# A change to a kernel

A Trainium2 kernel in Tile for eight cores. Each change is traced through the code before it is run; then its result is given, and at the end why.

## The inputs

From the reference program:

~~~python
D_MODEL = 1024
BATCH = 1
SEQ = 512
DEPTH = 1
NORM_EPS = 1e-6
RWKV_HEAD = 64
RWKV_HEADS = D_MODEL // RWKV_HEAD
RWKV_DIM = RWKV_HEADS * RWKV_HEAD
DECAY_LORA = 64
ICLR_LORA = 64
GATE_LORA = 160
GN_EPS = 64e-5
RWKV_SPLIT = (RWKV_DIM, RWKV_DIM, RWKV_DIM, DECAY_LORA, ICLR_LORA, GATE_LORA)
RWKV_COLS = sum(RWKV_SPLIT)
NSA_HEAD = 64
NSA_HEADS = D_MODEL // NSA_HEAD
NSA_GROUPS = 4
NSA_HPG = NSA_HEADS // NSA_GROUPS
NSA_KV = NSA_GROUPS * NSA_HEAD
CMP_BLOCK = 32
CMP_STRIDE = 16
CMP_HIDDEN = 128
SLC_BLOCK = 64
N_SELECT = 16
WINDOW = 512
Q_BLOCK = 128
NSA_SPLIT = (NSA_HEADS * NSA_HEAD,) + (NSA_KV,) * 6 + (3 * NSA_HEADS,)
NSA_COLS = sum(NSA_SPLIT)
GATE_COLS = 2 * D_MODEL
IN_COLS = RWKV_COLS + NSA_COLS + GATE_COLS
D_FF = ((8 * D_MODEL // 3 + 255) // 256) * 256
CONV_W = 3
NEG_INF = -1e30
TINY = 1e-30
FORCE = 1e9
kernel_name = "hybrid_rwkv7_nsa_convffn"
~~~

The reference program's inputs, by name, type and shape, before any split over the cores:

~~~text
x: bfloat16 [1, 512, 1024]
norm_mix_pre: bfloat16 [1, 1024]
norm_mix_post: bfloat16 [1, 1024]
norm_ffn_pre: bfloat16 [1, 1024]
norm_ffn_post: bfloat16 [1, 1024]
w_in: bfloat16 [1, 1024, 8016]
rwkv_mu: bfloat16 [1, 3360]
rwkv_w0: bfloat16 [1, 1024]
rwkv_w2: bfloat16 [1, 64, 1024]
rwkv_a0: bfloat16 [1, 1024]
rwkv_a2: bfloat16 [1, 64, 1024]
rwkv_g2: bfloat16 [1, 160, 1024]
rwkv_k_k: bfloat16 [1, 1024]
rwkv_k_a: bfloat16 [1, 1024]
rwkv_r_k: bfloat16 [1, 16, 64]
rwkv_ln_w: bfloat16 [1, 1024]
rwkv_ln_b: bfloat16 [1, 1024]
cmp_pos_k: bfloat16 [1, 32, 64]
cmp_w1_k: bfloat16 [1, 2048, 128]
cmp_w2_k: bfloat16 [1, 128, 64]
cmp_pos_v: bfloat16 [1, 32, 64]
cmp_w1_v: bfloat16 [1, 2048, 128]
cmp_w2_v: bfloat16 [1, 128, 64]
w_branch_rwkv: bfloat16 [1, 1024, 1024]
w_branch_nsa: bfloat16 [1, 1024, 1024]
w_out: bfloat16 [1, 1024, 1024]
ffn_up: bfloat16 [1, 1024, 5632]
ffn_conv_w: bfloat16 [1, 3, 5632]
ffn_conv_b: bfloat16 [1, 5632]
ffn_down: bfloat16 [1, 2816, 1024]
~~~

## The kernel

This version passes the check below. Parts that the changes do not touch are left out, as marked.

~~~python
import numpy as np
import ml_dtypes
import concourse.bass as bass
from concourse import mybir
BF = mybir.dt.bfloat16
F32 = mybir.dt.float32
AF = mybir.ActivationFunctionType
OP = mybir.AluOpType
AX = mybir.AxisListType
GROUPS = [list(range(8))]
P = 128
S = 512
D = 1024
DFF = 2816
RW = 3360
NSA0 = RW
GATE0 = RW + 2608
NCMP = 31
NEG = -1.0e30
DECAY_C = float(np.exp(-0.5) * 0.5)
FT = [(0, 128), (128, 128), (256, 96)]
def input_shard_spec():
# ... lines 23 to 52 left out
    lv = []
# ... lines 54 to 63 left out
    pair = (i128[:, None] % 32 == i128[None, :] % 32).astype(np.float32)
# ... lines 65 to 91 left out
FIFO = {"sums", "nm", "pbc", "pb", "PT", "osc", "ux", "sl", "st", "p_at", "p_pt", "p_po", "p_z", "p_up"}
class _Tl:
    def __init__(s, shape, dt, make, cls, cap, psum):
        s.shape, s.dt, s.make, s.cls, s.cap, s.psum = list(shape), dt, make, cls, cap, psum
        s.slot, s.obj = 0, None
        s.users, s.acc, s.seq, s.lastpe = [], [], 0, None
    def real(s):
        if s.obj is None:
            s.obj = s.make(s.shape, s.dt, s.slot)
        return s.obj
    def __getitem__(s, idx):
        return _Ap(s, ()).__getitem__(idx)
class _Ap:
    def __init__(s, tl, chain, reg=None, free=0):
        s.tl, s.chain, s.reg, s.free = tl, chain, reg, free
    def __getitem__(s, idx):
        if s.reg is not None:
            return _Ap(s.tl, s.chain + (("__getitem__", (idx,), {}),), s.reg, s.free)
        ix = idx if isinstance(idx, tuple) else (idx,)
        reg, free = [], 1
        for d, n in enumerate(s.tl.shape):
            i = ix[d] if d < len(ix) else slice(None)
            if isinstance(i, slice):
                a, b = i.start or 0, n if i.stop is None else i.stop
            else:
                a, b = i, i + 1
            reg.append((a, b))
            if d:
                free *= b - a
        return _Ap(s.tl, (("__getitem__", (idx,), {}),), tuple(reg), free)
    def _m(s, name, *a, **k):
        return _Ap(s.tl, s.chain + ((name, a, k),), s.reg, s.free)
    def rearrange(s, *a, **k):
        return s._m("rearrange", *a, **k)
    def unsqueeze(s, *a, **k):
        return s._m("unsqueeze", *a, **k)
    def to_broadcast(s, *a, **k):
        return s._m("to_broadcast", *a, **k)
    def real(s):
        r = s.tl.real()
        for name, a, k in s.chain:
            r = getattr(r, name)(*a, **k)
        return r
class _Op:
    __slots__ = ("eng", "emits", "dur", "lat", "preds", "succs", "tls", "prio", "end", "n", "left", "kb", "idx", "name", "kb2", "nm")
class _Sched:
    def brk(s):
        s.cut = True
    def __init__(s):
        s.ops, s.last_sp, s.tags, s.bias, s.cnt, s.cut = [], None, {}, 0.0, {}, False
    def add(s, eng, emit, dur, lat, reads, writes, kb=0, name=""):
        o = s.ops[-1] if s.ops and eng == "PE" and s.ops[-1].eng == "PE" else None
        if o is not None and (s.cut or o.dur > PE_MAX or o.kb is not writes[0].tl):
            o = None
        s.cut = False
        merged = o is not None
        if merged:
            o.emits.append(emit)
            o.dur += dur
        else:
            o = _Op()
            o.eng, o.emits, o.dur, o.lat, o.kb, o.name = eng, [emit], dur, lat, kb, name
            import sys as _s; f=_s._getframe(1)
            while f.f_code.co_name in ("call","add","coll"): f=f.f_back
            o.kb2=f.f_lineno
            o.preds, o.tls, o.idx, o.prio = {}, [], len(s.ops), s.bias
            if eng == "PE":
                o.kb, o.dur = writes[0].tl, dur + PE_SW
        def dep(p, same_ok):
            if p is not o:
                o.preds[p] = max(o.preds.get(p, 0.0), 0.0 if p.eng == eng and (same_ok or eng == "SP") else p.lat)
        for wr, aps in ((False, reads), (True, writes)):
            for ap in aps:
                tl = ap.tl
                if tl not in o.tls:
                    o.tls.append(tl)
                    if not tl.users and tl.cls is None and tl.make.tag is not None:
                        old = s.tags.get(tl.make.tag)
                        if old is not None:
                            for p in old.users:
                                dep(p, False)
                        s.tags[tl.make.tag] = tl
                    if not tl.users and tl.cls in FIFO:
                        tl.seq = s.cnt[tl.cls] = s.cnt.get(tl.cls, 0) + 1
                    tl.users.append(o)
                if tl.psum and wr and eng == "PE":
                    if tl.lastpe is not None:
                        dep(tl.lastpe, True)
                    tl.lastpe = o
                for p, reg, pw in tl.acc:
                    if not (wr or pw):
                        continue
                    if tl.psum and (p.eng == "PE") != (eng == "PE"):
                        hit = True
                    else:
                        hit = all(a < d and c < b for (a, b), (c, d) in zip(reg, ap.reg))
                    if hit:
                        dep(p, eng == "PE")
                if wr:
                    tl.acc = [x for x in tl.acc if not all(c <= a and b <= d for (a, b), (c, d) in zip(x[1], ap.reg))]
                tl.acc.append((o, ap.reg, wr))
        if eng == "SP":
            if s.last_sp is not None:
                o.preds.setdefault(s.last_sp, 0.0)
            s.last_sp = o
        o.n = len(o.preds)
        if not merged:
            s.ops.append(o)
        return o
    def run(s, caps, t0, total):
        ops = s.ops
        for o in ops:
            o.succs, o.end = [], None
        for o in ops:
            for p, l in o.preds.items():
                p.succs.append((o, l))
        for o in reversed(ops):
            m = 0.0
            for q, l in o.succs:
                m = max(m, l + q.prio)
            o.prio += m + o.dur
        engs = {}
        free = {}
        chan = t0
        live, nxt = {}, {}
        slots = {}
        ready = {o: t0 for o in ops}
        for o in ops:
            o.left = o.n
            engs.setdefault(o.eng, [])
            free[o.eng] = t0
            if o.n == 0:
                engs[o.eng].append(o)
        users_left = {}
        for o in ops:
            for tl in o.tls:
                users_left[tl] = users_left.get(tl, 0) + 1
        tl_end = {}
        started = set()
        order = []
        left = len(ops)
        def pool(tl):
            return "PSUM" if tl.psum else tl.cls
        def slot_time(o):
            t = 0.0
            for tl in o.tls:
                if tl.cls is None or tl in started:
                    continue
                if live.get(tl.cls, 0) >= tl.cap or (tl.seq and tl.seq != nxt.get(tl.cls, 0) + 1):
                    return None
                ps = slots.setdefault(pool(tl), [0.0] * (total if tl.psum else tl.cap))
                fr = [x for x in ps if x is not None]
                if not fr:
                    return None
                t = max(t, min(fr))
            return t
        while left:
            best = None
            for e, cand in engs.items():
                fe = free[e]
                starts = []
                for o in cand:
                    st = slot_time(o)
                    if st is None:
                        continue
                    starts.append((max(fe, ready[o], st), o))
                if not starts:
                    continue
                mn = min(x[0] for x in starts)
                st, o = max((x for x in starts if x[0] <= mn + 0.08), key=lambda x: (x[1].prio, -x[1].idx))
                if best is None or st < best[0]:
                    best = (st, o, e)
            if best is None:
                raise RuntimeError("schedule stuck: " + " ".join(c.name for v in engs.values() for c in v[:3]))
            st, o, e = best
            for tl in o.tls:
                if tl.cls is None or tl in started:
                    continue
                ps = slots[pool(tl)]
                cnd = [(x, i) for i, x in enumerate(ps) if x is not None]
                old = [c for c in cnd if c[0] <= st]
                x, i = max(old) if old and not tl.psum else min(cnd)
                ps[i] = None
                tl.slot = i
                live[tl.cls] = live.get(tl.cls, 0) + 1
                nxt[tl.cls] = nxt.get(tl.cls, 0) + 1
                started.add(tl)
            end = st + o.dur
            free[e] = end + (0.0 if e == "PE" else 0.025)
            if o.eng == "SP" and o.kb:
                chan = max(chan, st + 1.2) + o.kb / 180.0
                o.lat = chan + 0.6 - end
            o.end = end
            engs[e].remove(o)
            order.append((st, o))
            left -= 1
            for tl in o.tls:
                users_left[tl] -= 1
                tl_end[tl] = max(tl_end.get(tl, 0.0), end + 0.12)
                if tl.cls is not None and users_left[tl] == 0:
                    slots[pool(tl)][tl.slot] = tl_end[tl]
                    live[tl.cls] -= 1
            for q, l in o.succs:
                ready[q] = max(ready[q], end + (o.lat if o.eng == "SP" and o.kb and q.eng != "SP" else l))
                q.left -= 1
                if q.left == 0:
                    engs[q.eng].append(q)
        return order
class _Mk:
    def __init__(s, pool, name, tag, fmt=None):
        s.pool, s.name, s.tag, s.fmt = pool, name, tag, fmt
    def __call__(s, shape, dt, slot):
        if s.fmt is not None:
            return s.pool.tile(shape, dt, name=f"{s.fmt}{slot}", tag=f"{s.fmt}{slot}")
        return s.pool.tile(shape, dt, name=s.name, tag=s.tag or s.name)
class _Eng:
    def __init__(s, sch, eng, real):
        s.sch, s.eng, s.real = sch, eng, real
    def cost(s, name, a, k, out):
        e = s.eng
        aps = [x for x in list(a) + list(k.values()) if isinstance(x, _Ap)]
        free = out.free if isinstance(out, _Ap) else 128
        small = any(x is not out and x.free == 1 for x in aps)
        if name in ("tensor_reduce", "bn_stats"):
            free = a[1].free
        if e == "PE":
            r = out.reg[0][1] - out.reg[0][0]
            f = 0.25 if r <= 32 else 0.5 if r <= 64 else 1.0
            return max(0.02, free * PE_NS * f)
        bf = all(x.tl.dt == BF and not x.tl.psum for x in aps if x.free > 1)
        if e == "DVE":
            rate = 0.96
            if name == "tensor_tensor_scan":
                rate = 0.48
            elif bf and name == "tensor_tensor":
                rate = 1.92
            elif bf and name in ("tensor_scalar", "tensor_copy"):
                rate = 3.84
            return 0.068 + (0.06 if small else 0.0) + free / rate / 1e3
        if e == "ACT":
            return 0.05 + free / 1200.0 + (0.093 if small else 0.0)
        if e == "POOL":
            if k.get("op") == OP.pow or OP.pow in a:
                return 0.35 + 0.16 * free
            if name == "memset":
                return 0.03 + free * 0.0008
            if name == "tensor_scalar" and not small:
                return 0.1 + free * 0.00095
            return 0.1 + free * (0.0028 if small and out.tl.dt == F32 else 0.002)
        return 0.4
    def __getattr__(s, name):
        def call(*a, **k):
            kb = k.pop("kb", 0)
            out = a[0] if a else k.get("out")
            writes = [x for x in (out, k.get("accum_out")) if isinstance(x, _Ap)]
            reads = [x for x in list(a[1:]) + [v for q, v in k.items() if q not in ("out", "accum_out")] if isinstance(x, _Ap)]
            dur = s.cost(name, a, k, out)
            lat = 0.12
            if name == "dma_start":
                if s.eng == "POOL":
                    dur, lat = 0.45, 4.2 if not sch_late[0] else 8.0
                else:
                    dur, lat = 0.4, 2.3
            def emit():
                f = lambda x: x.real() if isinstance(x, _Ap) else x() if callable(x) else x
                return getattr(s.real, name)(*[f(x) for x in a], **{q: f(v) for q, v in k.items()})
            return s.sch.add(s.eng, emit, dur, lat, reads, writes, kb, name)
        return call
PE_NS = 0.0006
PE_MAX = 0.6
PE_SW = 0.05
sch_late = [0]
T_START = 8.6
BIAS = {}
def kernel(tc, ins, outs):
    nc = tc.nc
    sch = _Sched()
    sch_late[0] = 0
    V, A, G, T, SY = (_Eng(sch, e, r) for e, r in (("DVE", nc.vector), ("ACT", nc.scalar), ("POOL", nc.gpsimd), ("PE", nc.tensor), ("SP", nc.sync)))
    out = outs[0]
    big, off, kaug_np, caug_np, qaug_np = _tables()
    d_const = nc.inline_tensor(big, name="d_const")
    d_kaug = nc.inline_tensor(kaug_np, name="d_kaug")
    d_caug = nc.inline_tensor(caug_np, name="d_caug")
    d_qaug = nc.inline_tensor(qaug_np, name="d_qaug")
    NB = big.shape[1]
    ET = mybir.EngineType
    def bc(ap, shape):
        return ap.to_broadcast(shape)
    with (
        tc.sbuf_pool(name="w", bufs=1) as wp_,
        tc.psum_pool(name="pp", bufs=1) as pp_,
        tc.manual_schedule(engines={ET.PE, ET.Pool, ET.DVE, ET.Activation, ET.SP}),
    ):
        def W(shape, dt, name, tag=None):
            return _Tl(shape, dt, _Mk(wp_, name, tag), None, 0, False)
        def R(cls, cap, shape, dt):
            return _Tl(shape, dt, _Mk(wp_, None, None, "r_" + cls), cls, cap, False)
        def PS(cls, shape, dt=F32):
            return _Tl(shape, dt, _Mk(pp_, None, None, "ps"), "p_" + cls, CAPS[cls], True)
        CAPS = dict(ht=6, pj=3, sm=2, lv=3, at=3, pt=2, po=2, z=2, tl=4, up=3)
        def mixt():
            return R("uu", 3, [P, S], F32)
        x_sb = W([P, 4, D], BF, "x_sb", "t0")
        x0 = ins["x"]
        cst = W([P, NB], BF, "cst")
        gm8 = W([8, P], BF, "gm8")
        for i in range(2):
            SY.dma_start(out=x_sb[:, i, :], in_=x0[0, i * 128:(i + 1) * 128, :], kb=150)
        SY.dma_start(out=cst[:, 0:P], in_=d_const[:, 0:P], kb=32)
        for i in range(2, 4):
            SY.dma_start(out=x_sb[:, i, :], in_=x0[0, i * 128:(i + 1) * 128, :], kb=150)
        SY.dma_start(out=gm8[:], in_=ins["norm_mix_pre"][0, :].rearrange("(k p) -> k p", p=P), kb=2)
        def C(name):
            o, n = off[name]
            return cst[:, o:o + n]
        ident = C("ident")
        nhalf = W([P, 16], F32, "nhalf")
        vrow = W([16, P], BF, "vrow")
        G.memset(vrow[:], 0.0)
        G.memset(nhalf[:], -0.5)
        regs = {}
        def pid():
            if "s" not in regs:
                regs["s"] = nc.sync.partition_id()
            return regs["s"]
        def grp():
            if "r" not in regs:
                regs["r"] = nc.sync.snap(pid() // 2)
            return regs["r"]
        vidx = {}
        mu = ins["rwkv_mu"]
        for r, nm in enumerate(("mu_l0", "mu_l1", "mu_l2", "mu_r", "mu_k", "mu_v", "w0", "a0", "k_k", "k_a", "r_k", "ln_w", "ln_b")):
            vidx[nm] = r
        G.dma_start(out=vrow[0:2, :], in_=mu[0, 3072:3328].rearrange("(k p) -> k p", p=P))
        for nm in ("w0", "a0", "k_k", "k_a"):
            G.dma_start(out=vrow[vidx[nm]:vidx[nm] + 1, :], in_=ins["rwkv_" + nm][0:1, :])
        G.dma_start(out=vrow[2:3, 0:32], in_=mu[0:1, 3328:3360])
        ss = W([P, 4], F32, "ss")
        rstd = W([P, 4], F32, "rstd")
        hT = W([P, 8, S], BF, "hT", "t1")
        dgs = []
        for i in range(4):
            junk = R("junk", 2, [P, D], BF)
            if i % 2 == 0:
                A.activation(junk[:], x_sb[:, i, :], AF.Square, accum_out=ss[:, i:i + 1])
            else:
                V.scalar_tensor_tensor(junk[:], x_sb[:, i, :], 1.0, x_sb[:, i, :], OP.mult, OP.mult, accum_out=ss[:, i:i + 1])
            V.tensor_scalar(ss[:, i:i + 1], ss[:, i:i + 1], 1.0 / D, 1e-6, OP.mult, OP.add)
            G.tensor_tensor(rstd[:, i:i + 1], ss[:, i:i + 1], nhalf[:, 0:1], OP.pow)
            dg = W([P, P], BF, f"dg{i}")
            V.tensor_scalar(dg[:], ident, rstd[:, i:i + 1], None, OP.mult)
            dgs.append(dg)
        gm = W([P, 8], F32, "gm")
        pg8 = PS("sm", [P, 8], BF)
        T.transpose(pg8[:], gm8[:], cst[0:8, 0:8])
        V.tensor_copy(gm[:], pg8[:])
        for k in range(8):
            pt = PS("ht", [P, 4, P])
            for i in range(4):
                sch.brk()
                T.matmul(pt[:, i, :], x_sb[:, i, k * 128:(k + 1) * 128], dgs[i][:], start=True, stop=True)
            if k % 2:
                V.tensor_scalar(hT[:, k, :], pt[:].rearrange("p a b -> p (a b)"), gm[:, k:k + 1], None, OP.mult)
            else:
                A.activation(hT[:, k, :], pt[:].rearrange("p a b -> p (a b)"), AF.Copy, scale=gm[:, k:k + 1])
        sch_late[0] = 1
        G.dma_start(out=vrow[10:11, :], in_=ins["rwkv_r_k"][:, :, :].rearrange("o h n -> o (h n)"))
        for nm in ("ln_w", "ln_b"):
            G.dma_start(out=vrow[vidx[nm]:vidx[nm] + 1, :], in_=ins["rwkv_" + nm][0:1, :])
        w_in = ins["w_in"][0, :, :].rearrange("(k p) c -> p k c", p=P)
        wl = W([P, 8, 288], BF, "wl", "g_wl")
        wrkv = W([P, 6192], BF, "wrkv", "t4")
        wr = lambda j, k: wrkv[:, (8 * j + k) * 128:(8 * j + k) * 128 + 128]
        wkv3 = wrkv[:, 3072:6192].rearrange("p (k c) -> p k c", k=8)
        wkv = lambda k, a, b: wrkv[:, 3072 + 390 * k + a:3072 + 390 * k + b]
        wzq = W([P, 3, 8, P], BF, "wzq", "t0")
        SY.dma_start(out=vrow[3:6, :], in_=lambda: mu[0, 0:3072].rearrange("(j c) -> j c", c=1024)[:, bass.ds(pid() * 128, 128)], kb=2)
        SY.dma_start(out=wl[:], in_=w_in[:, :, 3072:3360], kb=460)
        for j in (1, 0, 2):
            SY.dma_start(out=wrkv[:, 1024 * j:1024 * j + 1024].rearrange("p (k c) -> p k c", k=8), in_=lambda j=j: w_in[:, :, bass.ds(pid() * 128 + j * 1024, 128)], kb=256)
        w2 = W([P, P], BF, "w2")
        g2 = W([P, 2, P], BF, "g2")
        SY.dma_start(out=w2[0:64, :], in_=ins["rwkv_w2"][0, :, :], kb=16)
        SY.dma_start(out=w2[64:128, :], in_=ins["rwkv_a2"][0, :, :], kb=16)
        SY.dma_start(out=cst[:, P:NB], in_=d_const[:, P:NB], kb=300)
        SY.dma_start(out=wzq[:, 2, :, :], in_=lambda: w_in[:, :, bass.ds(pid() * 128 + NSA0, 128)], kb=256)
        for sl_, j in enumerate((0, 1, 2, 4, 3, 5)):
            SY.dma_start(out=wkv3[:, :, 64 * sl_:64 * sl_ + 64], in_=lambda j=j: w_in[:, :, bass.ds(grp() * 64 + (NSA0 + 1024 + 256 * j), 64)], kb=128)
        SY.dma_start(out=wkv3[:, :, 384:390], in_=lambda: w_in[:, :, bass.ds(pid() * 6 + (NSA0 + 2560), 6)], kb=60)
        w1 = W([P, 32, P], BF, "w1", "t2")
        wc2 = W([P, 2, 64], BF, "wc2")
        posr = W([32, P], BF, "posr")
        qT = W([P, 2, S], BF, "qT")
        kT = W([P, 2, S], BF, "kT")
        kcT = W([P, 32], BF, "kcT")
        for h in range(2):
            SY.dma_start(out=qT[64:68, h, :], in_=lambda h=h: d_qaug[bass.ds(pid(), 1), h, :, :].rearrange("o r s -> (o r) s"), kb=4)
            SY.dma_start(out=kT[64:68, h, :], in_=d_kaug[:, :], kb=4)
        SY.dma_start(out=kcT[64:68, :], in_=d_caug[:, :], kb=1)
        for h, nm in enumerate("kv"):
            SY.dma_start(out=w1[64 * h:64 * h + 64, :, :], in_=ins["cmp_w1_" + nm][0, :, :].rearrange("(l d) c -> d l c", d=64), kb=512)
            SY.dma_start(out=wc2[:, h, :], in_=ins["cmp_w2_" + nm][0, :, :], kb=16)
            SY.dma_start(out=posr[:, 64 * h:64 * h + 64], in_=ins["cmp_pos_" + nm][0, :, :], kb=4)
        SY.dma_start(out=g2[:, 0, :], in_=ins["rwkv_g2"][0, 0:128, :], kb=32)
        SY.dma_start(out=g2[0:32, 1, :], in_=ins["rwkv_g2"][0, 128:160, :], kb=8)
        for j in range(2):
            SY.dma_start(out=wzq[:, j, :, :], in_=lambda j=j: w_in[:, :, bass.ds(pid() * 128 + (GATE0 + 1024 * j), 128)], kb=256)
        wA = W([P, 8, D], BF, "wA", "wA")
        wB = W([P, 8, D], BF, "wB")
        wO = W([P, 8, D], BF, "wO")
        SY.dma_start(out=wA[:], in_=ins["w_branch_rwkv"][0, :, :].rearrange("(k p) c -> p k c", p=P), kb=1200)
        SY.dma_start(out=wB[:], in_=ins["w_branch_nsa"][0, :, :].rearrange("(k p) c -> p k c", p=P), kb=1200)
        xs = W([P, 2, 256], BF, "xs")
        for g in range(4):
            SY.dma_start(out=xs[32 * g:32 * g + 32, :, :], in_=lambda g=g: x0[0, :, :].rearrange("(u q) d -> q u d", u=2)[bass.ds(pid() * 32, 32), :, 256 * g:256 * g + 256], kb=16)
        gr4 = W([4, 3, 256], BF, "gr4")
        for n, nm in enumerate(("norm_mix_post", "norm_ffn_pre", "norm_ffn_post")):
            SY.dma_start(out=gr4[:, n, :], in_=ins[nm][0, :].rearrange("(g c) -> g c", g=4), kb=2)
        SY.dma_start(out=wO[:], in_=ins["w_out"][0, :, :].rearrange("(k p) c -> p k c", p=P), kb=1400)
        vrow2 = W([24, P], BF, "vrow2")
        G.memset(vrow2[:], 0.0)
        for j in range(2):
            for ti, (fo, fn) in enumerate(FT):
                r = (j * 3 + ti) * 4
                SY.dma_start(out=vrow2[r:r + 3, 0:fn], in_=lambda j=j, fo=fo, fn=fn: ins["ffn_conv_w"][0, :, bass.ds(pid() * 352 + (DFF * j + fo), fn)], kb=1)
                SY.dma_start(out=vrow2[r + 3:r + 4, 0:fn], in_=lambda j=j, fo=fo, fn=fn: ins["ffn_conv_b"][0:1, bass.ds(pid() * 352 + (DFF * j + fo), fn)], kb=1)
        sch.bias = BIAS.get("w", 0.0)
        vc = W([P, 16], F32, "vc")
        ps = PS("sm", [P, 16], BF)
        T.transpose(ps[:, 0:10], vrow[0:10, :], cst[0:10, 0:10])
        V.tensor_copy(vc[:, 0:10], ps[:, 0:10])
        ps = PS("sm", [P, 16], BF)
        T.transpose(ps[:, 0:16], vrow[0:16, :], cst[0:16, 0:16])
        V.tensor_copy(vc[:, 10:13], ps[:, 10:13])
        def vcol(name, n=P, p0=0):
            r = vidx[name]
            return vc[p0:p0 + n, r:r + 1]
        mu0 = vidx["mu_l0"]
        omm = W([P, 6], F32, "omm")
        V.tensor_scalar(omm[:], vc[:, mu0:mu0 + 6], -1.0, 1.0, OP.mult, OP.add)
        hb = W([P, 8], F32, "hb")
        w0i = vidx["w0"]
        V.tensor_scalar(hb[:, 0:2], vc[:, w0i:w0i + 2], 0.5, None, OP.mult)
        V.tensor_scalar(hb[:, 2:4], vc[:, w0i + 2:w0i + 4], -1.0, None, OP.mult)
        V.tensor_scalar(hb[:, 4:5], hb[:, 3:4], 1.0, None, OP.add)
        oab = W([P, 2, 8, 2, 32], BF, "oab")
        def proj(lhs, n=P):
            pp = PS("pj", [P, S])
            for k in range(8):
                T.matmul(pp[0:n, :], lhs(k), hT[:, k, :], start=(k == 0), stop=(k == 7))
            return pp
        def mix(pp, mi, name, n=P):
            t = mixt()
            A.activation(t[0:n, :], pp[0:n, :], AF.Copy, scale=omm[0:n, mi:mi + 1])
            o = W([P, S], BF, name)
            V.scalar_tensor_tensor(o[0:n, 1:S], pp[0:n, 0:S - 1], vc[0:n, mu0 + mi:mu0 + mi + 1], t[0:n, 1:S], OP.mult, OP.add)
            G.tensor_copy(o[0:n, 0:1], t[0:n, 0:1])
            return o
# ... lines 551 to 558 left out
        PC = W([P, 8, 1], F32, "PC")
# ... lines 560 to 570 left out
        sch.bias = BIAS.get("kr", 0.0)
        kr = mix(proj(lambda k: wr(1, k)), 4, "kr")
# ... lines 573 to 593 left out
        AR = W([P, 8, 2, 64], BF, "AR")
        BK = W([P, 2, 8, 64], BF, "BK")
# ... lines 596 to 601 left out
        kb = W([P, S], BF, "kb", "g_kkr")
        V.tensor_tensor(kb[:], kk[:], an[:], OP.mult)
        V.tensor_tensor(BK[:, 0, :, :], r3(kb), Ei[:], OP.mult)
        sch.bias = BIAS.get("rr", 0.0)
        rr = mix(proj(lambda k: wr(0, k)), 3, "rr")
        V.tensor_tensor(AR[:, :, 1, :], r3(rr), E1[:], OP.mult)
        sch.bias = BIAS.get("vv", 0.0)
        vv = mix(proj(lambda k: wr(2, k)), 5, "vv")
# ... lines 610 to 613 left out
        HS = [slice(0, 64), slice(64, 128)]
# ... lines 615 to 617 left out
        ABR = W([P, 8, 2, 64], BF, "ABR")
        AKR = W([P, 8, 2, 64], BF, "AKR")
        RHS = W([P, 8, 2, 64], BF, "RHS")
        Am = W([P, 5, 8, 64], BF, "Am", "g_Am")
        WU = W([P, 8, 2, 64], BF, "WU")
        MT = W([P, 8, 64], BF, "MT")
# ... lines 624 to 629 left out
        def each(hf):
            for c in range(4 * hf, 4 * hf + 4):
                for h in HS:
                    yield c - 4 * hf, c, h
        sch.bias = BIAS.get("am", 0.0)
# ... lines 635 to 656 left out
        sch.bias = BIAS.get("lv", 0.0)
        TKV = W([P, 2, 3, 4, 64], BF, "TKV")
# ... lines 659 to 661 left out
        for l in range(5):
            sch.bias = BIAS.get("lv", 0.0)
            for hf in range(2):
# ... lines 665 to 667 left out
                X = tnt(f"X{hf}")
# ... lines 669 to 682 left out
            if l == 0:
                sch.bias = BIAS.get("akr", 0.0)
                for hf in range(2):
                    q4 = H4[hf]
                    pt = PS("pj", [P, 4, 64], BF)
                    for c4, c, h in each(hf):
                        T.transpose(pt[h, c4, :], AR[h, c, 0, :], i64(h))
                    A.copy(RHS[:, q4, 0, :], pt[:])
                    pt = PS("pj", [P, 4, P])
                    for c4, c, h in each(hf):
                        T.matmul(pt[h, c4, :], BK[h, 1, c, :], AR[h, c, :, :].rearrange("p a b -> p (a b)"), start=True, stop=True)
                    V.tensor_tensor(AKR[:, q4, :, :].rearrange("p c a b -> p c (a b)"), pt[:], mts, OP.mult)
                    pt = PS("pj", [P, 3, 4, 64], BF)
                    for c4, c, h in each(hf):
                        T.transpose(pt[h, 0, c4, :], vv[h, c * 64:(c + 1) * 64], i64(h))
                        T.transpose(pt[h, 1, c4, :], BK[h, 0, c, :], i64(h))
                        T.transpose(pt[h, 2, c4, :], BK[h, 1, c, :], i64(h))
                    A.copy(TKV[:, hf, :, :, :], pt[:])
                    pxx = PS("pj", [P, 4, 64])
                    for c4, c, h in each(hf):
                        T.matmul(pxx[h, c4, :], AKR[h, c, 0, :], Vt(h, c), start=True, stop=True)
                    A.copy(RHS[:, q4, 1, :], pxx[:])
        for hf in range(2):
            q4 = H4[hf]
            pt = PS("lv", [P, 4, P])
            for c4, c, h in each(hf):
                T.matmul(pt[h, c4, :], TT[hf][h, c4, :], RHS[h, c, :, :].rearrange("p a b -> p (a b)"), start=True, stop=True)
            (V.tensor_copy if hf == 0 else A.copy)(WU[:, q4, :, :].rearrange("p c a b -> p c (a b)"), pt[:])
            pt = PS("lv", [P, 2, 4, 64])
            for c4, c, h in each(hf):
                T.matmul(pt[h, 0, c4, :], WU[h, c, 0, :], Bt(h, c), start=True, stop=True)
# ... lines 714 to 716 left out
            V.tensor_tensor(R2[:, q4, :], pt[:, 1, :, :], AR[:, q4, 1, :], OP.add)
        sch.bias = BIAS.get("z", 0.0)
        Z = W([P, 8, 64], BF, "Z")
        for c in range(7):
            pz = PS("z", [P, 64])
            for h in HS:
                T.matmul(pz[h, :], Kt(h, c), Vt(h, c), start=True, stop=False)
                T.matmul(pz[h, :], Bt(h, c), WU[h, c, 1, :], start=False, stop=(c == 0))
            sch.brk()
            if c > 0:
                for h in HS:
                    T.matmul(pz[h, :], MT[h, c, :], Z[h, c, :], start=False, stop=True)
            V.tensor_scalar(Z[:, c + 1, :], pz[:], PC[:, c, :], None, OP.mult)
        sch.bias = BIAS.get("lo1", 0.0)
        sg = W([P, 2, S], BF, "sg")
        lo1 = mix(proj(lambda k: wl[:, k, 128:256]), 1, "lo1")
        A.activation(sg[:, 0, :], lo1[:], AF.Tanh, scale=0.5)
        lo2 = mix(proj(lambda k: wl[:, k, 256:288], 32), 2, "lo2", 32)
        A.activation(sg[0:32, 1, :], lo2[0:32, :], AF.Tanh, scale=0.5)
        G.tensor_scalar(sg[:, 0, :], sg[:, 0, :], 0.5, 0.5, OP.mult, OP.add)
        G.tensor_scalar(sg[0:32, 1, :], sg[0:32, 1, :], 0.5, 0.5, OP.mult, OP.add)
        rk = W([P, S], BF, "rk")
        V.tensor_scalar(rk[:], rr[:], vcol("r_k"), None, OP.mult)
        G.tensor_tensor(rk[:], rk[:], k1[:], OP.mult)
        pg = PS("pj", [P, S])
        T.matmul(pg[:], g2[:, 0, :], sg[:, 0, :], start=True, stop=False)
        T.matmul(pg[:], g2[0:32, 1, :], sg[0:32, 1, :], start=False, stop=True)
        gg = W([P, S], BF, "gg", "g_th")
        A.copy(gg[:], pg[:])
        pb = PS("pj", [P, S])
        T.matmul(pb[:], C("ones_blk"), rk[:], start=True, stop=True)
        bon = W([P, S], F32, "bon")
        V.tensor_tensor(bon[:], pb[:], vv[:], OP.mult)
        A.activation(bon[:], bon[:], AF.Identity, bias=vcol("ln_b"))
        yn = W([P, 8, 64], BF, "yn", "g_invb")
        oo = W([P, S], BF, "oo", "g_k2")
        for hf in range(2):
            sch.bias = BIAS.get(f"y{hf}", 0.0)
            py = PS("lv", [P, 4, 64])
            for c4 in range(4):
                c = 4 * hf + c4
                for h in HS:
                    T.matmul(py[h, c4, :], AKR[h, c, 1, :], Vt(h, c), start=True, stop=False)
                    T.matmul(py[h, c4, :], ABR[h, c, 1, :], WU[h, c, 1, :], start=False, stop=(c == 0))
                if c > 0:
                    for h in HS:
                        T.matmul(py[h, c4, :], R2[h, c, :], Z[h, c, :], start=False, stop=True)
            mv = W([P, 4, 2], F32, f"mv{hf}")
            for c4 in range(4):
                st = R("st", 4, [P, 6], F32)
                V.bn_stats(st[:], py[:, c4, :])
                V.bn_aggr(mv[:, c4, :], st[:])
            rs = W([P, 2, 4, 1], F32, f"rs{hf}")
            V.tensor_scalar(rs[:, 0, :, :], mv[:, :, 1:2], 64e-5, None, OP.add)
            G.tensor_tensor(rs[:, 1, :, :], rs[:, 0, :, :], nhalf[:, 0:4].unsqueeze(2), OP.pow)
            for c4 in range(4):
                V.tensor_scalar(yn[:, 4 * hf + c4, :], py[:, c4, :], mv[:, c4, 0:1], rs[:, 1, c4, :], OP.subtract, OP.mult)
            po = PS("lv", [P, 4, 64], BF)
            for c4, c, h in each(hf):
                T.transpose(po[h, c4, :], yn[h, c, :], i64(h))
            sl_ = slice(256 * hf, 256 * hf + 256)
            V.scalar_tensor_tensor(oo[:, sl_], po[:].rearrange("p a b -> p (a b)"), vcol("ln_w"), bon[:, sl_], OP.mult, OP.add)
            V.tensor_tensor(oab[:, hf, :, 0, :], oo[:, sl_].rearrange("p (s t) -> p s t", t=32), gg[:, sl_].rearrange("p (s t) -> p s t", t=32), OP.mult)
        sch.bias = BIAS.get("q", 0.0)
        pp = proj(lambda k: wzq[:, 2, k, :])
        A.activation(qT[0:64, 0, :], pp[0:64, :], AF.Copy, scale=0.125)
        A.activation(qT[0:64, 1, :], pp[64:128, :], AF.Copy, scale=0.125)
        sch.bias = BIAS.get("kt", 0.0)
        pp = proj(lambda k: wkv(k, 128, 256))
        A.copy(kT[0:64, 0, :], pp[0:64, :])
        A.copy(kT[0:64, 1, :], pp[64:128, :])
        sch.bias = BIAS.get("cmp", 0.0)
        kcv = W([P, S], BF, "kcv")
        pp = proj(lambda k: wkv(k, 0, 128))
        A.copy(kcv[:], pp[:])
        vt = W([P, 4, 2, 64], BF, "vt")
# ... lines 793 to 801 left out
        sch.bias = BIAS.get("cmp", 0.0)
# ... lines 803 to 808 left out
        pp = PS("sm", [P, 32], BF)
# ... lines 810 to 831 left out
        def coll(src, dst, a2a_, dur):
            def emit():
                d, s_ = dst.real(), src.real()
                with tc.collective(replica_groups=GROUPS, shared_outs=[d], sems=1) as cc:
                    (recv,) = cc.sems
                    if a2a_:
                        inc = cc.remote_dma_broadcast_einops(d, s_, remote_sem=recv, rearrange="R P S F -> S P R F")
                    else:
                        inc = cc.remote_dma_broadcast_einops(d, s_, remote_sem=recv, repeat="R P F -> S P R F")
                    cc.wait_inc(recv, inc, acquire=[d])
            sch.add("POOL", emit, dur, 2.0, [src], [dst], 0, "coll")
        sch.bias = BIAS.get("zg", 0.0)
        zg = W([P, 8, 2, 2, 32], BF, "zg", "g_Lc")
# ... lines 845 to 859 left out
        for i in range(4):
# ... lines 861 to 878 left out
            PT = R("PT", 4, [P, S], BF)
# ... lines 880 to 884 left out
            for gi in range(0, 4, per):
# ... lines 886 to 899 left out
                PT = R("PT", 4, [P, S], BF)
# ... lines 901 to 914 left out
        sch.bias = BIAS.get("misc", 0.0)
        pairf = W([P, P], F32, "pairf")
        G.tensor_copy(pairf[:], C("pair"))
# ... lines 918 to 934 left out
        SY.dma_start(out=wD[:, 0:2, :], in_=ins["ffn_down"][0, 0:256, :].rearrange("(k p) c -> p k c", p=P), kb=300)
        SY.dma_start(out=wD[0:96, 2, :], in_=ins["ffn_down"][0, 256:352, :], kb=110)
        oall = W([P, 2, 8, 2, 32], BF, "oall", "g_u1")
        QG = [slice(32 * g, 32 * g + 32) for g in range(4)]
# ... lines 939 to 944 left out
        fall = W([P, 2, 8, 256], BF, "fall", "wA")
# ... lines 946 to 948 left out
        def rstat(u, n, sap):
            j2 = R("j2", 2, [P, 256], BF)
            A.activation(j2[:], sap, AF.Square, accum_out=s3[:, u, n, 0:1])
            pq = PS("sm", [P, 1])
            T.matmul(pq[:], pairf[:], s3[:, u, n, 0:1], start=True, stop=True)
            V.tensor_scalar(s3[:, u, n, 1:2], pq[:], 1.0 / D, 1e-6, OP.mult, OP.add)
            G.tensor_tensor(s3[:, u, n, 2:3], s3[:, u, n, 1:2], nhalf[:, 0:1], OP.pow)
            return s3[:, u, n, 2:3]
        def tr2(src, cls):
            ph = PS("tl", [P, 2, P], BF)
            for b in range(2):
                T.transpose(ph[:, b, :], src[:, 128 * b:128 * b + 128], ident)
            o = R(cls, 2, [P, 2, P], BF)
            V.tensor_copy(o[:], ph[:])
            return o
        def mixer(u):
            sch.bias = BIAS.get(f"mixer{u}", 0.0)
            ob = oab[:, u, :, :, :].rearrange("p s a t -> p s (a t)")
            coll(ob, oall[:, u, :, :, :].rearrange("p s a t -> p s (a t)"), True, 1.7)
            ms = []
            for a, w in enumerate((wA, wB)):
                pb_ = PS("tl", [P, 256])
                for k in range(8):
                    for g in range(4):
                        T.matmul(pb_[QG[g], :], oall[:, u, k, a, :], w[:, k, 256 * g:256 * g + 256], start=(k == 0), stop=(k == 7))
                m_ = tmp()
                V.tensor_tensor(m_[:], pb_[:], zs[:, u, a, :], OP.mult)
                ms.append(m_)
            m = R("m", 2, [P, 256], BF)
            V.tensor_tensor(m[:], ms[0][:], ms[1][:], OP.add)
            mT = tr2(m, "mT")
            py = PS("tl", [P, 256])
            for b in range(2):
                for kg in range(4):
                    for g in range(4):
                        T.matmul(py[QG[g], :], mT[:, b, 32 * kg:32 * kg + 32], wO[:, 2 * kg + b, 256 * g:256 * g + 256],
                                 start=(b == 0 and kg == 0), stop=(b == 1 and kg == 3))
            r1 = rstat(u, 0, py[:])
            yg = tmp()
            V.tensor_tensor(yg[:], py[:], grow[:, 0, :], OP.mult)
            V.scalar_tensor_tensor(x1[:, u, :], yg[:], r1, xs[:, u, :], OP.mult, OP.add)
            r2 = rstat(u, 1, x1[:, u, :])
            xg = tmp()
            V.tensor_tensor(xg[:], x1[:, u, :], grow[:, 1, :], OP.mult)
            h2b = R("h2b", 2, [P, 256], BF)
            V.tensor_scalar(h2b[:], xg[:], r2, None, OP.mult)
            h2T = tr2(h2b, "h2T")
            coll(h2T[:].rearrange("p b q -> p (b q)"), hA[:, u, :, :], False, 2.8)
        def up(u):
            sch.bias = BIAS.get(f"up{u}", 0.0)
            hu = hA[:, u, :, :].rearrange("p r (b g t) -> p b g r t", b=2, g=4)
            for ti, (fo, fn) in enumerate(FT):
                us = []
                for j in range(2):
                    pp = PS("up", [P, 256])
                    for b in range(2):
                        for g in range(4):
                            T.matmul(pp[0:fn, :].rearrange("p (r t) -> p r t", t=32), wU[:, j, 2 * g + b, fo:fo + fn], hu[:, b, g, :, :],
                                     start=(b == 0 and g == 0), stop=(b == 1 and g == 3))
                    b0 = (j * 3 + ti) * 4
                    uu = R("ux", 4, [P, 258], F32)
                    n1, n2 = (256, 256) if u == 0 else (255, 254)
                    if u == 0:
                        G.memset(uu[:, 256:258], 0.0)
                    A.activation(uu[0:fn, 0:256], pp[0:fn, :], AF.Identity, bias=v2[0:fn, b0 + 3:b0 + 4], scale=v2[0:fn, b0 + 2:b0 + 3])
                    if u == 1:
                        G.tensor_tensor(uu[0:fn, 0:2], uu[0:fn, 0:2], hal[0:fn, ti, j, :], OP.add)
                    V.scalar_tensor_tensor(uu[0:fn, 1:1 + n1], pp[0:fn, 0:n1], v2[0:fn, b0 + 1:b0 + 2], uu[0:fn, 1:1 + n1], OP.mult, OP.add)
                    V.scalar_tensor_tensor(uu[0:fn, 2:2 + n2], pp[0:fn, 0:n2], v2[0:fn, b0:b0 + 1], uu[0:fn, 2:2 + n2], OP.mult, OP.add)
                    if u == 0:
                        G.tensor_copy(hal[0:fn, ti, j, :], uu[0:fn, 256:258])
                    us.append(uu)
                sl = R("sl", 2, [P, 256], BF)
                A.activation(sl[0:fn, :], us[0][0:fn, 0:256], AF.Silu)
                V.tensor_tensor(actt[0:fn, u, ti, :], sl[0:fn, :], us[1][0:fn, 0:256], OP.mult)
        def down(u):
            sch.bias = BIAS.get(f"down{u}", 0.0)
            for kq in range(4):
                pd = PS("tl", [P, 2, 256])
                for k2_ in range(2):
                    kd = 2 * kq + k2_
                    for ti, (fo, fn) in enumerate(FT):
                        T.matmul(pd[:, k2_, :], wD[0:fn, ti, 128 * kd:128 * kd + 128], actt[0:fn, u, ti, :], start=(ti == 0), stop=(ti == 2))
                (A.copy if kq % 2 == 0 else V.tensor_copy)(part[:, u, :, 2 * kq:2 * kq + 2, :].rearrange("p r k t -> p k r t"), pd[:].rearrange("p k (r t) -> p k r t", t=32))
            coll(part[:, u, :, :, :].rearrange("p r k t -> p r (k t)"), pall[:, u, :, :, :].rearrange("p r k t -> p r (k t)"), True, 2.8)
        def final(u):
            sch.bias = BIAS.get(f"final{u}", 0.0)
            pf = PS("tl", [P, 256])
            for b in range(2):
                for r_ in range(8):
                    for g in range(4):
                        T.matmul(pf[QG[g], 128 * b:128 * b + 128], pall[:, u, r_, 2 * g + b, :], ident, start=(r_ == 0), stop=(r_ == 7))
            r3_ = rstat(u, 2, pf[:])
            t3 = tmp()
            V.tensor_tensor(t3[:], pf[:], grow[:, 2, :], OP.mult)
            V.scalar_tensor_tensor(fin[:, u, :], t3[:], r3_, x1[:, u, :], OP.mult, OP.add)
            coll(fin[:, u, :], fall[:, u, :, :], False, 2.8)
            for g in range(4):
                SY.dma_start(out=out[0, 256 * u:256 * u + 256, 256 * g:256 * g + 256].rearrange("(r t) c -> t r c", t=32), in_=fall[QG[g], u, :, :])
        for u in range(2):
            mixer(u)
        for u in range(2):
            up(u)
            down(u)
        for u in range(2):
            final(u)
        global DUMP
        DUMP = []
        for st, o in sch.run(CAPS, T_START, 8):
            r = [f() for f in o.emits]
            DUMP.append((st, o.eng, o.name, o.kb2 - 3, o.dur, o.prio, r))
~~~

## The check

Each version is built for the chip and then run in the instruction-level simulator with its race detector on. The run must end, and the outputs must be finite and agree with the reference within bounds. A version can fail by a data race, a semaphore race, a deadlock, NaN or inf, wrong values, a read of memory that it has not written, or a refusal by the build. The simulator fills memory that was never written with NaN and refuses most reads of bytes that still belong to an earlier tile. Tile gives a tile its slot at its first write; tiles of one tag take their slots in the order in which the code first writes them, while other ready work may be reordered; a deadlock over slots is found when the kernel is built. The race detector takes semaphore waits and drains, with what follows from them, as order. Queue order serves between TensorE's matmuls and transposes, except in the row-tile case below; on another engine it does not order a compute instruction's write after an earlier compute instruction's read, whatever the distance. It also counts as data races, when nothing orders them, two engines on one PSUM bank and 32-partition quadrant, reads included; two matmuls from different row tiles of one tiling mode into one bank and quadrant; and two Pool instructions in which different Q7 cores both read or both write the same 16 partitions, the cores being counted from each operand's start partition. A wait on an engine's compute instruction covers its earlier compute instructions. Most reads of SBUF or PSUM bytes last written under another tensor's name are refused, padding included.

## Change 1, to the kernel above

~~~diff
--- before.py
+++ after.py
@@ -434,11 +434,10 @@
         for i in range(4):
             junk = R("junk", 2, [P, D], BF)
             if i % 2 == 0:
-                A.activation(junk[:], x_sb[:, i, :], AF.Square, accum_out=ss[:, i:i + 1])
+                A.activation(junk[:], x_sb[:, i, :], AF.Square, scale=1.0 / 32, accum_out=ss[:, i:i + 1])
             else:
-                V.scalar_tensor_tensor(junk[:], x_sb[:, i, :], 1.0, x_sb[:, i, :], OP.mult, OP.mult, accum_out=ss[:, i:i + 1])
-            V.tensor_scalar(ss[:, i:i + 1], ss[:, i:i + 1], 1.0 / D, 1e-6, OP.mult, OP.add)
-            G.tensor_tensor(rstd[:, i:i + 1], ss[:, i:i + 1], nhalf[:, 0:1], OP.pow)
+                V.scalar_tensor_tensor(junk[:], x_sb[:, i, :], 1.0 / D, x_sb[:, i, :], OP.mult, OP.mult, accum_out=ss[:, i:i + 1])
+            G.tensor_scalar(rstd[:, i:i + 1], ss[:, i:i + 1], 1e-6, -0.5, OP.add, OP.pow)
             dg = W([P, P], BF, f"dg{i}")
             V.tensor_scalar(dg[:], ident, rstd[:, i:i + 1], None, OP.mult)
             dgs.append(dg)
~~~

### Trace

1. Hunk, one place only, the loop `for i in range(4)` over `x_sb`.
 - Even `i`: the ACT `AF.Square` gains `scale=1.0 / 32`. It touches `junk` (class "junk", cap 2), `x_sb` and `ss[:, i:i+1]`.
 - Odd `i`: the DVE `scalar_tensor_tensor` immediate goes from 1.0 to `1.0 / D`, on the same buffers.
 - The DVE `tensor_scalar` on `ss` (times 1/D, plus 1e-6) is removed.
 - The Pool `tensor_tensor(..., nhalf[:, 0:1], OP.pow)` becomes a Pool `tensor_scalar(rstd, ss, 1e-6, -0.5, OP.add, OP.pow)`.
 - No tag, shape or PSUM bank changes.

2. Even path arithmetic: is the scale applied before or after the square? The Trainium skill, on ScalarE, gives `out = func(scale * in + bias)`, so the element is (x/32)^2 = x^2/1024. D is 1024, and 32 squared is 1024. The accumulator output sums the function's fp32 results, so `ss[:, 0]` and `ss[:, 2]` hold the mean square. Scaling by a power of two is exact apart from subnormals.

3. Odd path: (x * 1/1024) * x, summed over 1024 elements, also gives the mean square in `ss[:, 1]` and `ss[:, 3]`. `junk` in bf16 now holds values 1024 times smaller. Its exponent range is that of fp32, and no printed line reads `junk` as an operand.

4. `rstd`: is the epsilon counted once, and in the right place? Before: (sum/1024 + 1e-6)^(-0.5). After, with op0 add 1e-6 and op1 pow -0.5: (mean + 1e-6)^(-0.5). A swapped base and exponent is the possible trap. The tensor is the left operand, as in `V.tensor_scalar(..., -1.0, 1.0, OP.mult, OP.add)` and in `OP.subtract, OP.mult` with mean then rs, so the base is the sum and the exponent is -0.5. The base is positive, so no NaN comes from pow.

5. Does anything else read `ss` and expect the removed rewrite? The printed readers of `ss` are only the lines of this loop; `rstat` uses `s3`, with its own 1/D line. `rstd[:, i:i+1]` is read only by the `dg` line. No stale scaling survives in printed code.

6. Operand legality: `ss` and `rstd` are fp32 `[P, 4]` in SBUF, so Pool touches no PSUM. Both scalars are fp32 immediates. The kernel already runs Pool `tensor_scalar` with two immediates (`sg`, 0.5, 0.5) and Pool pow through `tensor_tensor`. This exact pair of ops on Pool is new, and the Trainium skill does not say whether pow is allowed as the second op there. Nothing shown refuses it.

7. Ordering: with the DVE line gone, who makes Pool wait for `ss`? At `i=0`, ACT writes `ss[:, 0:1]` through `accum_out`; `call` puts `k.get("accum_out")` into `writes`, and Tile sees the real operands and generates the semaphore. At `i=1` and `i=3` the writer is DVE, at `i=2` ACT again. Pool then writes `rstd` column i, and DVE reads it as the pointer scalar of `dg`, a DVE-after-Pool edge as before. The removed instruction's own waits (DVE on ACT, Pool on DVE) are replaced by direct ones.

8. Pool neighbours: do successive Pool pows clash across Q7 cores? Columns 0 to 3 are distinct, and every operand starts at partition 0, so core k keeps partitions 16k to 16k+15. `nhalf` is still memset and still read by `rs` and `rstat`, so nothing goes unwritten; its first read merely moves later.

9. The list scheduler: does `cost` or slot selection break? `OP.pow in a` compares `_Ap` objects by identity, and floats fall through, so the POOL cost stays 0.35 + 0.16 = 0.51. `out.free` is 1. Four DVE ops fewer shift times. `junk`: trips 0 and 1 take two slots. Trip 2 takes one only once `live` falls below 2, which needs only `junk`'s single user to be scheduled. Trip 3 is the same. No cycle arises, because each `junk` user depends on `x_sb` alone.

10. Could the shifted schedule expose an order later on? `run` honours `preds` and FIFO classes whatever the times, and Tile derives the semaphores from the emitted order. PE order within a PSUM tile is held by `lastpe`. A stuck schedule cannot be excluded by hand, since some lines are left out, but no printed line ties it to these four ops.

11. Weighing: the algebra is identical up to rounding, and each moved read has a tracked writer. The riskiest access is Pool reading `ss[:, 0:1]` straight after ACT's accumulator write; the `writes` line carrying `accum_out`, with Tile's own tracking, closes it. The remaining doubt is the add/pow pair on Pool and the reshuffled schedule. The forecast is a pass.

Verdict before the run: it passes the check (chance of passing: 88 in 100).

### Result

The version was refused by the build.

~~~text
AssertionError: tensor_scalar on nc.gpsimd: op0=add and op1=pow must each be one of bypass, add, subtract, mult, max, min, is_equal, is_gt, is_ge, is_le, is_lt, the Pool engine's TENSOR_SCALAR op set (neuron-cc: NCC_IXCG966 "Instruction engine check failed (Pool)"; a bit-vector op pair is a Vector-engine-only form there, NCC_IBIR766). not_equal and the bit-vector ops run on nc.vector.tensor_scalar; divide, pow, mod and abs_max on neither engine's tensor_scalar
~~~

## Trying a fix

Step 6 named this doubt: add with pow as a scalar pair on Pool was new to the kernel. The message settles it: in `G.tensor_scalar(rstd[:, i:i + 1], ss[:, i:i + 1], 1e-6, -0.5, OP.add, OP.pow)` op1=pow lies outside the op set of Pool's tensor_scalar, while op0=add is in it. Pow is barred on `nc.vector.tensor_scalar` too, so a repair must keep it in Pool's `tensor_tensor` with `nhalf`.

~~~diff
--- before.py
+++ after.py
@@ -438,5 +438,6 @@
             else:
                 V.scalar_tensor_tensor(junk[:], x_sb[:, i, :], 1.0 / D, x_sb[:, i, :], OP.mult, OP.mult, accum_out=ss[:, i:i + 1])
-            G.tensor_scalar(rstd[:, i:i + 1], ss[:, i:i + 1], 1e-6, -0.5, OP.add, OP.pow)
+            G.tensor_scalar(ss[:, i:i + 1], ss[:, i:i + 1], 1e-6, None, OP.add)
+            G.tensor_tensor(rstd[:, i:i + 1], ss[:, i:i + 1], nhalf[:, 0:1], OP.pow)
             dg = W([P, P], BF, f"dg{i}")
             V.tensor_scalar(dg[:], ident, rstd[:, i:i + 1], None, OP.mult)
~~~

Add alone is in Pool's op set, and the `tensor_tensor` pow on `rstd` is the form that passed before. The scales 1/32 and 1/D stay, so `ss` still holds the mean square, and the epsilon is added once. Both Pool operations start at partition 0, so each Q7 core reads back only its own partitions, and Tile tracks the in-place write. The remaining risk is a reordered list schedule that gets stuck or exposes a left-out line. Chance of passing: 88 in 100.

The patched version passed the check.

The pass confirms that Pool's separate add and pow build, and that the `1.0 / 32` and `1.0 / D` scales give values within the bounds; the patched version was not run on a chip. It cures the fault and keeps the four DVE operations removed, but gives up the single Pool instruction per trip. "A repair must keep it" in `tensor_tensor` is too strong: a `Sqrt` ACTIVATE with a VectorE reciprocal is another route.

## Why change 1 failed

The deciding rule is the one that the build's message prints: each operation of a `tensor_scalar` has to be in the op set of its engine, so one permitted operation does not carry the other. Before the change, two instructions protected these lines: a DVE `tensor_scalar` whose operations were `OP.mult, OP.add`, and a Pool `tensor_tensor` that took its exponent from `nhalf[:, 0:1]`.

On a chip. The build refuses this version, so no program exists and nothing reaches a chip.

The trace in hindsight. Step 6 named the right pair but settled it with "Nothing shown refuses it", which treats the absence of a printed rule as permission. Its precedents did not carry over: `sg` uses `OP.mult, OP.add`, and the existing Pool pow is a `tensor_tensor`, another instruction.

The printed code gave a strong hint. Before the change, each printed pow (`rstd`, `rs`, `rstat`) was a `G.tensor_tensor` against a tile filled by `G.memset(nhalf[:], -0.5)`, while the epsilon was added in a separate `tensor_scalar`. A constant tile kept to supply an exponent suggests that the immediate form was unavailable. That is a hint, not proof.

Steps 2 and 3 hold: 32 squared is 1024, and the patched version passes with both scales. Step 9's cost of 0.51 follows from the code, but it concerns only the scheduler's model, which does not test whether an operation is legal. Step 11 kept the doubt about the pair yet gave it too little weight.

To carry over. When a change gives a `tensor_scalar` on Pool or VectorE a new op, alone or in a pair, check each op against that instruction's own op set on that engine; the same op working through `tensor_tensor` is no evidence. A constant tile that exists only to feed an exponent is a reason to suspect that the immediate form is refused.
